# A change to a kernel

A Trainium2 kernel in raw Bass. Each change is traced through the code before it is run; then its result is given, and at the end why.

## The inputs

From the reference program:

~~~python
D_MODEL = 1024
BATCH = 1
SEQ = 256
DEPTH = 1
D_MIX = D_MODEL
ATT_HEADS = 8
ATT_HEAD_DIM = 64
ATT_WIDTH = ATT_HEADS * ATT_HEAD_DIM
DILATED_PATTERNS = ((128, 1), (512, 4), (2048, 16))
Q_BLOCK = 128
ROPE_THETA = 10000.0
GLA_HEADS = 4
GLA_KEY_DIM = 64
GLA_VAL_DIM = 128
GLA_KEY_WIDTH = GLA_HEADS * GLA_KEY_DIM
GLA_VAL_WIDTH = GLA_HEADS * GLA_VAL_DIM
GLA_GATE_RANK = 16
GLA_GATE_NORMALIZER = 16.0
GLA_CHUNK = 64
IN_SPLITS = (ATT_WIDTH, ATT_WIDTH, ATT_WIDTH, GLA_KEY_WIDTH, GLA_KEY_WIDTH,
             GLA_VAL_WIDTH, GLA_VAL_WIDTH, GLA_GATE_RANK)
D_IN = sum(IN_SPLITS)
N_EXPERTS = 32
TOP_K = 4
D_FF = D_MODEL
SWIGLU_LIMIT = 7.0
SWIGLU_ALPHA = 1.702
MOE_BLOCK = 128
NORM_EPS = 1e-6
N_MOD = 6
DN_HEADS = 4
DN_HEAD_DIM = 128
DN_WIDTH = DN_HEADS * DN_HEAD_DIM
DN_CONV = 4
DN_CHUNK = 64
MB_HEADS = 8
MB_HEAD_DIM = 64
MB_WIDTH = MB_HEADS * MB_HEAD_DIM
MB_BLOCK = 256
MB_TOPK = 3
MB_QCHUNK = 32
N_BRANCH = 2
DEPTH_3 = 2
CHUNK = 64
HGRN_BLOCK = 16
A_DK = 128
def setup_inputs(seed=0):
    out = dict(first_inputs(seed))
    for name, value in second_inputs(seed + 1).items():
        if name != "x":
            out[name + "_2"] = value
    for name, value in third_inputs(seed + 2).items():
        if name != "x":
            out[name + "_3"] = value
    return out
def setup_inputs(seed=0):
    import zlib
    import numpy as np
    out = dict(_drawn_inputs(seed))
    spreads = {}
    factors = {'b_gate': 2.745,
     'router_b': 2.98,
     'b_gate_up': 7.382,
     'b_down': 8.0,
     'g_post_ffn': 3.481,
     'g_pre_2': 5.869,
     'g_post_2': 8.0,
     'dn_norm_g_2': 8.0,
     'norm_mix_g_3': 6.987,
     'norm_ffn_g_3': 7.462,
     'hgrn_norm_g_3': 8.0,
     'odd_conv_b_3': 200.0,
     'odd_norm_g_3': 200.0,
     'ffn_conv_b_3': 8.0,
     'final_g_3': 21.263,
     'odd_conv_w_3': 3.844}
    for name, (base, spread) in spreads.items():
        noise = np.random.default_rng([zlib.crc32(name.encode()), seed]).standard_normal(out[name].shape)
        drawn = base * np.exp(spread * noise) if base else spread * noise
        out[name] = jnp.asarray(drawn.astype(out[name].dtype))
    for name, factor in factors.items():
        out[name] = (out[name] * factor).astype(out[name].dtype)
    return out
~~~

## The kernel

This version passes the check below. Parts that the changes do not touch are left out, as marked.

~~~python
from contextlib import ExitStack
import itertools
import numpy as np
import concourse.bass as bass
from concourse import mybir
ALU = mybir.AluOpType
ACT = mybir.ActivationFunctionType
F32 = mybir.dt.float32
U32 = mybir.dt.uint32
I32 = mybir.dt.int32
AX = mybir.AxisListType
ADD, SUB, MUL, MAX, MIN = ALU.add, ALU.subtract, ALU.mult, ALU.max, ALU.min
D = 1024
# ... lines 14 to 18 left out
def const_table():
# ... lines 20 to 43 left out
    half = 32
# ... lines 45 to 53 left out
    at, cols, n = {}, [], 0
    for name, v in c.items():
        v = np.ascontiguousarray(v, dtype=np.float32)
        at[name] = (n, n + v.shape[1])
        n += v.shape[1]
        cols.append(v)
    return at, np.concatenate(cols, axis=1)
# ... lines 61 to 89 left out
        self.sem, self.at, self.n = sem, at, 0
# ... lines 91 to 98 left out
    def name(self, *key):
        self.at.made[key] = (self.sem, self.n)
    def leave(self, *key):
        left = self.at.gone.setdefault(key, [])
        if (self.sem, self.n) not in left:
            left.append((self.sem, self.n))
class Banks:
    def __init__(self, ps, at, lo=0, hi=8):
        self.ps, self.at, self.lo, self.n, self.k = ps, at, lo, hi - lo, 0
# ... lines 108 to 130 left out
        self.slots, self.sems, self.at, self.k, self.turn = slots, sems, at, 0, list(range(n))
# ... lines 132 to 155 left out
    def tile(self, rows, n, *key):
        return self.slots[self.at.number("slot", *key)][:, 0:rows // 128 * n].rearrange("p (k n) -> p k n", n=n)
# ... lines 158 to 168 left out
def heads(ap, n):
    return ap.rearrange("p (h d) -> p h d", h=n)
def bc(ap, n):
    return ap.unsqueeze(1).broadcast_to([128, n, ap.shape[1]])
# ... lines 173 to 206 left out
        f.XN, f.HT = sb("XN", [128, 2, D], c=ph), sb("HT", [128, 8, 256], c=ph)
# ... lines 208 to 222 left out
        f.S = sb("S", [128, 4, 2, 128], c=ph)
    with ExitStack() as ph:
        f = m.moe = Mem()
        f.XN, f.HT = sb("XN2", [128, 2, D], c=ph), sb("HT2", [128, 8, 256], c=ph)
# ... lines 227 to 240 left out
        f.XN, f.HT = sb("XN3", [128, 2, D], c=ph), sb("HT3", [128, 8, 256], c=ph)
# ... lines 242 to 258 left out
        f.OT, f.MX = f.HT, sb("MX", [128, 8, 256], c=ph)
    with ExitStack() as ph:
        f = m.even = Mem()
        f.XN, f.HT = sb("XE3", [128, 2, D], c=ph), sb("HE3", [128, 8, 256], c=ph)
# ... lines 263 to 268 left out
        f.LK, f.OT = sb("LK", [128, 4, 384], c=ph), sb("OTE", [128, 8, 256], c=ph)
    m.ffn = []
    for layer in range(2):
# ... lines 272 to 278 left out
        f.XN, f.HT = sb("XO3", [128, 2, D], c=ph), sb("HO3", [128, 8, 256], c=ph)
        f.CO, f.CI = sb("COo", [128, 8, 256], c=ph), sb("CIo", [128, 4, 260], c=ph)
        f.VX, f.OG = sb("VX", [128, 2, 8, 129], c=ph), sb("OG", [128, 2, D], c=ph)
        f.E8, f.GBI, f.CCM = sb("E8", [8, 6, 256], c=ph), sb("GBI", [8, 2], c=ph), sb("CCM", [128, 2, 16], c=ph)
# ... lines 283 to 291 left out
        ps = ctx.enter_context(nc.psum_tensor("ps", [128, 8, 512], F32))
        sems = {x: ctx.enter_context(nc.semaphore(x)) for x in SEMS}
        slots = [ctx.enter_context(nc.semaphore(f"weights_in_slot_{i}")) for i in range(len(m.SLOTS))]
        counted = Marks([sems["psum_ready"]], None)
# ... lines 296 to 298 left out
            T, out, m, ps, sems, slots, at_c, Marks([sems["psum_ready"]], counted))
# ... lines 300 to 305 left out
def programs(T, out, m, ps, sems, slots, at_c, at):
    pe, act, dve, pool = (Tally(sems[x], at) for x in (
        "psum_ready", "scalar_written", "vector_written", "gpsimd_written"))
    bank = Banks(ps, at)
    begun = {}
    ring = Ring(m.SLOTS, slots, at, 4)
    X, MOD, GR, AC2, st, CT, VT, CS, EPSC = m.X, m.MOD, m.GR, m.AC2, m.st, m.CT, m.VT, m.CS, m.EPSC
    def C(name, a=0, b=None):
        lo, hi = at_c[name]
        return CT[:, lo + a:(hi if b is None else lo + b)]
    def V(name, j=0, k=1):
        return VT[:, VAT[name] + j:VAT[name] + j + k]
    ident, ones = C("ident"), C("ones")
# ... lines 319 to 324 left out
    def own(e, tally):
        if tally.n:
            e.wait_ge(*tally.now)
# ... lines 328 to 334 left out
    def half(j, *key):
        return bank(*key, j - j % 2)[:, j % 2 * 256:j % 2 * 256 + 256]
# ... lines 337 to 386 left out
        for k, ready in ((0, "half mod"), (4, "mod")):
# ... lines 388 to 396 left out
    def first_put_act(e, k):
        e.wait_ge(*at("first", "f", k))
        for j in range(k, k + 2):
            e.activation(m.first.HT[:, j, :], half(j, "first", "f"), ACT.Identity, bias=MOD[:, 0, j:j + 1],
                         scale=MOD[:, 1, j:j + 1]).then_inc(*act())
# ... lines 402 to 497 left out
    ROW_BEFORE, ROWS_LANDED, before, landed = {}, {}, None, 0
# ... lines 499 to 512 left out
    def ada_acc_dve(e, n, ks=range(8), lo=0):
        _, _, _, ccol, _, _, _ = ADA[n]
        i = SIDE[n]
        w = ring.tile(1024, 512, "ada", n)
        if ks[0] == 0:
            e.wait_ge(*at("w", "ada", n))
            if n == 0:
                e.wait_ge(*at("cs"))
            if BEFORE[n] is not None:
                e.wait_ge(*at("ada summed", BEFORE[n]))
        for k in ks:
            acc = AC2[:, 2 * i + k % 2, lo:]
            c = CS[:, ccol + k:ccol + k + 1]
            if k < 2:
                e.tensor_scalar(acc, w[:, k, lo:], c, None, MUL).then_inc(*dve())
            else:
                own(e, dve)
                e.scalar_tensor_tensor(out=acc, in0=w[:, k, lo:], scalar=c, in1=acc, op0=MUL, op1=ADD).then_inc(*dve())
        if ks[-1] < 7:
            return
        dve.leave("w", "ada", n)
        own(e, dve)
        e.tensor_tensor(AC2[:, 2 * i, lo:], AC2[:, 2 * i, lo:], AC2[:, 2 * i + 1, lo:], ADD).then_inc(*dve("ada acc", n))
        if ADA[n][0] == "row":
            own(e, dve)
            e.wait_ge(sems["rows_landed"], ROWS_LANDED[n])
            j = ADA[n][4]
            e.tensor_tensor(AC2[0:1, 2 * i, :], AC2[0:1, 2 * i, :], m.ROW[0:1, 512 * j:512 * j + 512], ADD).then_inc(
                *dve("ada acc", n))
    def ada_sum_pe(e, n):
        kind, _, _, _, j, rest, _ = ADA[n]
        i = SIDE[n]
        b = bank.take(e, "ada", n)
        e.wait_ge(*at("ada acc", n))
        if kind == "cols":
            for f in range(4):
                ins = e.matmul(b[:, f:f + 1], AC2[:, 2 * i, cols(f)], ones[:, 0:1], start=True, stop=True,
                               skip_group_check=True)
        elif kind == "moe":
            rows = slice(64 * (j % 2), 64 * (j % 2) + 64)
            for k in range(8):
                ins = e.matmul(b[rows, k:k + 1], AC2[:, 2 * i, :].rearrange("q (p k) -> q k p", k=8)[:, k, :], ones[:, 0:1],
                               start=True, stop=True, skip_group_check=True)
        else:
            ins = e.matmul(b, ones, AC2[:, 2 * i, :], start=True, stop=True, skip_group_check=True)
        ins.then_inc(*pe("ada summed", n))
# ... lines 559 to 579 left out
    def ada_put_dve(e, n):
# ... lines 581 to 650 left out
    def turned_act(e, tag, dst, n, scale=None, shift=None):
# ... lines 652 to 664 left out
    def turned_dve(e, tag, dst, n, scale=None, shift=None):
# ... lines 666 to 678 left out
    def features(e, tag):
        e.wait_ge(*at(tag, "act"))
        e.wait_ge(*at(tag, "dve"))
# ... lines 682 to 686 left out
    def feats_pe(e, tag, wkey, w, n, HT, hook=None, after_=0):
        e.wait_ge(*at("w", *wkey))
        for j in range(0, n, 2):
            b = bank.take(e, tag, j)
            for i in range(2):
                ins = feat_pe(e, b[:, i * 256:i * 256 + 256], w, (j + i) * 128, 128, HT)
                if hook is not None and j + i == after_:
                    hook(e)
            ins.then_inc(*pe(tag, j))
        pe.leave("w", *wkey)
    def first_feats_pe(e, stage, tag, wkey, HT, t, hook=None):
# ... lines 698 to 715 left out
    def tok_pe(e, out_, w, c, n, HT, t, k0=0, start=True, stop=True):
# ... lines 717 to 721 left out
    def toks_pe(e, tag, wkey, w, HT):
        e.wait_ge(*at("w", *wkey))
        for t in range(2):
            b = bank.take(e, tag, t)
            tok_pe(e, b, w, 0, 512, HT, t).then_inc(*pe(tag, t))
        pe.leave("w", *wkey)
# ... lines 728 to 732 left out
    def copy_feats_act(e, tag, n, put):
        for j in range(n):
            if j % 2 == 0:
                e.wait_ge(*at(tag, j))
            put(j, half(j, tag)).then_inc(*act(tag, "out"))
            if j % 2:
                act.leave("bank", tag, j - 1)
    def out_part_pe(e, tag, OT, hf, t, ks=range(8)):
        w = ring.tile(1024, 512, tag, hf, 0)
        new, done = (tag, hf, t) not in begun, begun.get((tag, hf, t), 0) + len(ks) == 8
        begun[(tag, hf, t)] = begun.get((tag, hf, t), 0) + len(ks)
        b = bank.take(e, tag, hf, t, hold=True) if new else bank(tag, hf, t)
        if t == 0 and new:
            e.wait_ge(*at("w", tag, hf, 0))
        ins = tok_pe(e, b, w[:, ks[0]:ks[-1] + 1, :], 0, 512, OT, t, ks[0], new, done)
        if done:
            ins.then_inc(*pe(tag, hf, t))
# ... lines 750 to 756 stand in the diff
        else:
            order = [(0, t, s) for s in range(n) for t in range(2)] + [(1, 0, 0), (1, 1, 0)]
            order += [(1, t, s) for t in range(2) for s in range(1, n)]
        for hf, t, s in order:
            rows, k0 = parts[s]
            w = ring.tile(rows, 512, tag, hf, s)
# ... lines 763 to 768 stand in the diff
                hook(e)
                ins = tok_pe(e, b, w[:, h:, :], 0, 512, OT, t, k0 + h, False, True)
            else:
                ins = tok_pe(e, b, w, 0, 512, OT, t, k0, s == 0, s == n - 1)
            if s == n - 1:
                ins.then_inc(*pe(tag, hf, t))
                bank.drop(tag, hf, t)
            elif t:
                ins.then_inc(*pe())
            if t:
                pe.leave("w", tag, hf, s)
# ... lines 780 to 784 left out
    def squares_act(e, base, t, hf, src, scratch, *to):
        e.activation(scratch, src, ACT.Square, accum_out=st[:, base + 2 * hf + t:base + 2 * hf + t + 1]).then_inc(
            *(act(to[0], "squares", t, hf) if to else act()))
        if hf == 0:
            own(e, act)
            e.activation(st[:, base + 4 + t:base + 5 + t], st[:, base + t:base + t + 1], ACT.Identity, bias=EPSC[:, :],
                         scale=1.0 / D).then_inc(*act())
# ... lines 792 to 796 left out
        for hf in range(2):
# ... lines 798 to 803 left out
        for hf in range(2):
# ... lines 805 to 809 left out
    def norm_turn_pe(e, f, tag, t):
        for hf in range(2):
            b = bank.take(e, tag, "n", t, hf)
            e.wait_ge(*at(tag, "xn", t, hf))
            for j in range(4):
                ins = e.transpose(b[:, cols(j)], f.XN[:, t, cols(4 * hf + j)], ident)
            ins.then_inc(*pe(tag, "n", t, hf))
# ... lines 817 to 841 left out
        for hf, t in ((0, 0), (1, 0)) if by_token else ((0, 0), (0, 1), (1, 0)):
# ... lines 843 to 869 left out
        for hf in range(2):
# ... lines 871 to 874 left out
        for hf, t in parts:
# ... lines 876 to 880 left out
        for hf in ((1,) if len(parts) == 3 else (0, 1)):
# ... lines 882 to 895 left out
    def post_norm_act(e, o, scratch, f, tag, slot, parts=((0, 0), (0, 1), (1, 0))):
        root_table_act(e)
        for hf, t in parts:
            post_part_act(e, o, scratch, hf, t)
        x_squares_act(e, f, tag, 0)
        for hf in ((1,) if len(parts) == 3 else (0, 1)):
# ... lines 902 to 953 left out
    def attention_dve(e, tag, f, mask, PT, O, step=None):
        for t in range(2):
            nk, c0 = 128 * (t + 1), 0 if t == 0 else 128
            mx = f.att_m
# ... lines 958 to 1085 left out
    def first_pe(e):
# ... lines 1087 to 1090 left out
        toks_pe(e, "q1", ("q1",), ring.tile(1024, 512, "q1"), F1.HT)
# ... lines 1092 to 1098 left out
        toks_pe(e, "k1", ("k1",), ring.tile(1024, 512, "k1"), F1.HT)
# ... lines 1100 to 1102 left out
        toks_pe(e, "v1", ("v1",), ring.tile(1024, 512, "v1"), F1.HT)
# ... lines 1104 to 1106 left out
        feats_pe(e, "qk1", ("qk1",), ring.tile(1024, 512, "qk1"), 4, F1.HT)
# ... lines 1108 to 1181 left out
    def turned_half_act(e, name, t, k0, scale=1.0):
        e.wait_ge(*at(name, t))
        e.activation(F1.HT[:, k0:k0 + 4, cols(t)], bank(name, t).rearrange("p (k q) -> p k q", k=4), ACT.Copy,
                     scale=scale).then_inc(*act(name, "out", t))
# ... lines 1186 to 1196 left out
        e.activation(bb, bb, ACT.Exp, scale=-1.0).then_inc(*act())
# ... lines 1198 to 1202 left out
        e.activation(qd, bb, ACT.Exp, scale=1.0 / 16).then_inc(*act("exp qd"))
        e.activation(ki, bb, ACT.Exp, scale=-1.0 / 16).then_inc(*act("exp ki"))
        e.wait_ge(*at("ke diff"))
        e.activation(ke, ke, ACT.Exp, scale=1.0 / 16).then_inc(*act("exp ke"))
# ... lines 1207 to 1361 left out
    def before(x, n=1):
# ... lines 1363 to 1420 left out
    def gather_act(e, x):
        i, old = side(x), before(x, 2 if x[0] == "pair" else 1)
        after(e, old, "gu", 3)
        for k in range(0, 8, 4):
            e.wait_ge(*at(x, "xe", k))
            for j in range(4):
                e.activation(FM.XE[:, i, k + j, :], bank(x, "xe", k)[:, cols(j)], ACT.Identity, bias=MOD[:, 2, k + j:k + j + 1],
                             scale=MOD[:, 3, k + j:k + j + 1]).then_inc(*act(x, "xe out"))
# ... lines 1429 to 1507 left out
        for hf in range(2):
# ... lines 1509 to 1524 left out
        for hf in range(2):
# ... lines 1526 to 1573 left out
    def more_gather_act(e, x, j):
        e.wait_ge(*at(x, "xe", j, 0))
        for k in range(8):
            e.activation(XM(j)[:, k, :], bank(x, "xe", j, 0)[:, 64 * k:64 * k + 64], ACT.Identity, bias=MOD[:, 2, k:k + 1],
                         scale=MOD[:, 3, k:k + 1]).then_inc(*wide["act"](x, "xe out", j))
# ... lines 1579 to 1841 left out
        bank.user = list(gu_bank.user) + list(bank2.user)
# ... lines 1843 to 1873 left out
    def moe_dve(e):
# ... lines 1875 to 1915 left out
        mx = FM.mxc
# ... lines 1917 to 1941 left out
    F2 = m.second
    wi2 = T["w_in_2"][0]
    SG = [GR[:, g:g + 2, :].rearrange("p b (j t) -> p b j t", j=4) for g in (0, 3)]
# ... lines 1945 to 1948 left out
    W5, W6 = ([F2.XN[:, t, h * 512:h * 512 + 512] for t in range(2)] for h in range(2))
# ... lines 1950 to 1952 left out
        for hf in range(2):
# ... lines 1954 to 1970 left out
        for hf in range(2):
# ... lines 1972 to 2010 left out
    def turn_heads_act(e, name, t, k0, scale=1.0):
        e.wait_ge(*at(name, t))
        e.activation(F2.OT[:, k0:k0 + 4, cols(t)], bank(name, t).rearrange("p (k q) -> p k q", k=4), ACT.Copy,
                     scale=scale).then_inc(*act(name, "out"))
# ... lines 2015 to 2122 left out
    def inverse_dve(e, t, s):
        p, tok = F2.per[t], cols(t)
        W = (W5[t], W6[t])
        def left(i):
# ... lines 2127 to 2129 left out
            e.tensor_tensor(heads(W[i % 2], 4), heads(p.aT[:, :], 4), bc(C(f"H{2 << i}"), 4), MUL).then_inc(*dve("left", t, i))
        if s == 0:
            e.tensor_tensor(heads(W5[t], 4), bc(C("U64"), 4), ex(F2.BG[:, t, 4:8], 128), MUL).then_inc(*dve())
            e.tensor_tensor(heads(W6[t], 4), bc(ident, 4), ex(F2.BG[:, t, 0:4], 128), MUL).then_inc(*dve("d in", t))
        if s == 1:
            e.wait_ge(*at("dr", t))
            e.wait_ge(*at("eR", t))
            e.tensor_tensor(heads(W5[t], 4), heads(bank("dr", t), 4), ex(F2.GC[:, t, 0, :], 128), SUB).then_inc(*dve())
# ... lines 2138 to 2157 stand in the diff
            own(e, dve)
            e.tensor_tensor(p.qk[:, :], bank("dq", t), W5[t], MUL).then_inc(*dve())
            dve.leave("bank", "dq", t)
            e.wait_ge(*at("dkv", t))
            e.tensor_tensor(heads(p.kb, 4), heads(bank("dkt", t), 4), ex(F2.GC[:, t, 1, :], 128), MUL).then_inc(*dve())
            e.tensor_tensor(heads(p.kg[:, :], 4), heads(bank("dkt", t), 4), ex(F2.GC[:, t, 2, :], 128), MUL).then_inc(*dve())
            dve.leave("bank", "dkt", t)
            e.tensor_tensor(heads(p.vb[:, :], 4), heads(bank("dvt", t), 4), ex(F2.BG[:, t, 0:4], 128), MUL).then_inc(*dve())
# ... lines 2166 to 2171 left out
        if 4 <= s < 13 and s % 2 == 0:
            i = (s - 4) // 2
            if i < 4:
                e.wait_ge(*at("dT", t, i))
                e.tensor_tensor(p.T[:, :], p.T[:, :], bank("dT", t, i), SUB).then_inc(*dve("T", t, i + 1))
                dve.leave("bank", "dT", t, i)
            e.wait_ge(*at("dV", t, i))
            e.tensor_tensor(p.U[:, :], p.U[:, :], bank("dV", t, i), SUB).then_inc(*dve("U", t, i + 1))
# ... lines 2180 to 2235 left out
    def attended_piece_pe(e, s):
        if s in (0, 5, 7):
            ada_sum_pe(e, {0: 23, 5: 24, 7: 25}[s])
        sg_piece_pe(e, s)
# ... lines 2240 to 2247 stand in the diff
        for t in range(2):
            b = bank.take(e, "zd", t)
# ... lines 2250 to 2255 left out
        for g, name in ((0, "qm"), (1, "km")):
            ada_sum_pe(e, 19 + g)
            feats_pe(e, name, (name,), ring.tile(1024, 512, name), 4, F2.HT)
# ... lines 2259 to 2266 left out
        for n, name in ((21, "vm"), (22, "zm")):
            ada_sum_pe(e, n)
            toks_pe(e, name, (name,), ring.tile(1024, 512, name), F2.HT)
# ... lines 2270 to 2277 left out
        for s in range(2, 14):
# ... lines 2279 to 2287 left out
            if s == 10:
                ada_sum_pe(e, 28)
# ... lines 2290 to 2297 left out
        e.wait_ge(*at(("hn2", 1), "out"))
        turn_heads_pe(e, "heads2 turned", 1, 0)
# ... lines 2300 to 2309 stand in the diff
        features(e, "second")
        for g in range(3):
# ... lines 2312 to 2316 left out
            copy_feats_act(e, ("cv", g), 4, lambda j, p: e.activation(F2.CI[i][:, j, 3:259], p, ACT.Copy))
# ... lines 2318 to 2326 left out
        e.activation(sp, sp, ACT.Exp, scale=-1.0).then_inc(*act())
# ... lines 2328 to 2330 left out
        e.activation(F2.AD[:, 0:4], F2.AD[:, 0:4], ACT.Exp).then_inc(*act("bg", "softplus"))
# ... lines 2332 to 2418 left out
    def second_dve(e):
# ... lines 2420 to 2497 left out
        for hf in range(2):
            for j in range(4):
                if j % 2 == 0:
                    e.wait_ge(*at(("proj", 2 * hf), j))
                e.tensor_tensor(F2.MX[:, 4 * hf + j, :], half(j, ("proj", 2 * hf)), SG[hf][:, 0, j, :], MUL).then_inc(*dve())
                if j % 2:
# ... lines 2504 to 2510 stand in the diff
    wie = T["even_w_in_3"][0]
# ... lines 2512 to 2522 left out
    def even_pool(e):
        ada_step_pool(e, 30)
        ada_step_pool(e, 32)
        for i, L in enumerate(LEVELS):
            if L:
# ... lines 2528 to 2531 left out
                e.tensor_tensor(heads(KL, 4)[:, :, cols(0)], FE.ka[:, :, cols(0)], FE.lf[:, :, cols(0)], MUL).then_inc(
# ... lines 2533 to 2535 left out
    PIECES_AFTER = ((4,), (5, 6), (7,), (8,), (9,), (10,), (11,), ())
# ... lines 2537 to 2548 left out
    def even_piece_act(e, s):
        name, i = (("eqb", s), ("ekb", s - 4))[s // 4] if s < 8 else (("evb", "eia", "ega")[s // 2 - 4], s % 2)
        e.wait_ge(*at(name, i))
        b = bank(name, i)
        if s >= 8:
            to = {"evb": FE.vb, "eia": FE.ia, "ega": FE.ga}[name]
            e.activation(to[:, i, :], b, ACT.Silu if name == "ega" else ACT.Copy).then_inc(*act(name, "out", i))
        elif name == "eqb":
            e.activation(FE.qb[:, i, :], b[:, 0:256], ACT.Copy, scale=float(128 ** -0.5)).then_inc(*act(name, "out"))
        else:
            e.activation(FE.kb[:, i, :], b[:, 0:256], ACT.Copy).then_inc(*act(name, "out"))
        act.leave("bank", name, i)
# ... lines 2561 to 2615 left out
    def even_turn_act(e, t):
        e.wait_ge(*at("OTe", t, 0))
        for k in range(2):
            e.activation(FE.OT[:, k, cols(t)], bank("OTe", t, 0)[:, cols(k)], ACT.Copy, scale=V("hgrn_norm_g_3", k)).then_inc(
                *act("OTe", "act", t))
        act.leave("bank", "OTe", t, 0)
    def even_turn_dve(e, t):
        e.wait_ge(*at("OTe", t, 2))
        for k in range(2):
            e.tensor_scalar(FE.OT[:, 2 + k, cols(t)], bank("OTe", t, 2)[:, cols(k)], V("hgrn_norm_g_3", 2 + k), None, MUL).then_inc(
                *dve("OTe", "dve", t))
        dve.leave("bank", "OTe", t, 2)
# ... lines 2628 to 2638 stand in the diff
                ada_sum_pe(e, 32)
            for s in PIECES_AFTER[i]:
# ... lines 2641 to 2662 left out
        for hf, t in ((0, 0), (1, 0), (0, 1)):
# ... lines 2664 to 2677 left out
        enter_pe(e, m.ffn[0], "ffn0", ("fa", 0, 0), ("fa", 0, 0))
        end(pe, "pe", "even")
    def even_act(e):
        features(e, "even")
        copy_feats_act(e, "eqa", 4, lambda j, p: e.activation(FE.qa[:, j, :], p, ACT.Copy))
        copy_feats_act(e, "elf", 4, lambda j, p: e.activation(FE.lf[:, j, :], p, ACT.Copy))
        own(e, act)
        bcu = flat4(FE.bcu)
        e.activation(flat4(FE.ka), flat4(FE.lf), ACT.Sigmoid, scale=-1.0).then_inc(*act("eka"))
        e.activation(bcu, flat4(FE.lf), ACT.Abs).then_inc(*act())
        own(e, act)
# ... lines 2689 to 2701 stand in the diff
                e.activation(heads(FE.Q1[:, :], 4), FE.bcu[:, :, 128:256], ACT.Exp).then_inc(*act("K1Q1 exp"))
            if i == 3:
# ... lines 2704 to 2712 left out
            if i == 4:
                own(e, act)
# ... lines 2715 to 2722 stand in the diff
        e.activation(FE.S0[:, :], bank("eS0"), ACT.Copy).then_inc(*act("eS0", "out"))
        act.leave("bank", "eS0")
        even_piece_act(e, 12)
        for hd in range(4):
            e.wait_ge(*at("ev", hd))
            e.activation(FE.OT[:, 4 + hd, :], bank("ev", hd)[:, 0:256], ACT.Copy).then_inc(*act("ev", "out"))
            act.leave("bank", "ev", hd)
        even_piece_act(e, 13)
# ... lines 2731 to 2810 left out
    FFN_ADA = (range(34, 40), range(40, 42))
    FFN_PARTS = ((1024, 0), (1024, 8), (768, 16))
    def ffn_sync(e, layer):
        w = T["ffn_w_in_3"][layer]
        for c, name in ((0, "fa"), (FFN, "fg")):
            for g, n in GROUPS:
                ring.load(e, w[:, c + 512 * g:c + 512 * g + 128 * n], 1024, 128 * n, name, layer, g)
                if name == "fa" and g < len(FFN_ADA[layer]):
                    ada_load(e, FFN_ADA[layer][g])
        out_sync(e, ("outf", layer), T["ffn_w_out_3"][layer], FFN_PARTS)
    def ffn_pe(e, layer):
        f, tag = m.ffn[layer], f"ffn{layer}"
        first_feats_pe(e, tag, ("fa", layer, 0), ("fa", layer, 0), f.HT, 1)
# ... lines 2824 to 2839 stand in the diff
        e.wait_ge(*at("cf cleared", layer))
        for g, n in GROUPS:
# ... lines 2842 to 2845 left out
            af = f.A[:, 4 * g:4 * g + n, :].rearrange("p j t -> p (j t)")
            e.activation(af, af, ACT.Gelu_apprx_tanh).then_inc(*act("gelu", layer, g))
        if layer == 0:
            gated_norm_act(e, m.odd, "odd", 5)
        end(act, "act", tag)
    def ffn_dve(e, layer, grslot):
        f, tag = m.ffn[layer], f"ffn{layer}"
        e.memset(f.CI[:, :, :, 0:2], 0.0).then_inc(*dve("cf cleared", layer))
# ... lines 2854 to 2859 stand in the diff
                ada_put_dve(e, 41)
            e.wait_ge(*at(("fa", layer, g), "out"))
            for j in range(n):
                i = 4 * g + j
                cw, ci, o = 66 * layer + i, f.CI[:, g % 2], f.A[:, i, :]
                e.tensor_scalar(o, ci[:, j, 0:256], V("ffn_conv_w_3", cw), V("ffn_conv_b_3", 22 * layer + i), MUL, ADD).then_inc(
                    *dve())
                for k in (1, 2):
# ... lines 2868 to 2882 stand in the diff
            gated_norm_dve(e, ("outf", 0), grslot, m.odd, "odd", 5, by_token=False)
        end(dve, "dve", tag)
    FO = m.odd
# ... lines 2886 to 2892 left out
        for hf in range(2):
            ring.load(e, wio[:, 1024 + 512 * hf:1536 + 512 * hf], 1024, 512, "ov", hf)
        for hf in range(2):
            ring.load(e, wio[:, 2048 + 512 * hf:2560 + 512 * hf], 1024, 512, "og", hf)
        out_sync(e, "outo", T["odd_w_out_3"][0], ((1024, 0),))
    def odd_pool(e):
        e.memset(FO.GP[:, :], 0.0).then_inc(*pool("gate parts", "cleared"))
# ... lines 2900 to 2904 left out
        hf, t = s // 2, s % 2
# ... lines 2906 to 2916 left out
    def odd_heads_pe(e, g):
        for k in range(4 * g, 4 * g + 4, 2):
            b = bank.take(e, "OTo", k)
            for t in range(2):
                e.wait_ge(*at(("hno", g, t), "out"))
                for j in range(2):
                    ins = e.transpose(b[:, j * 256 + t * 128:j * 256 + t * 128 + 128], FO.O[:, t, cols(k + j)], ident)
            ins.then_inc(*pe("OTo", k))
    def og_piece_act(e, s):
        hf, t = s // 2, s % 2
# ... lines 2927 to 2929 left out
    def odd_gates_pe(e):
        b = bank.take(e, "gates")
        e.wait_ge(*at("gate parts", "out"))
# ... lines 2933 to 2936 left out
    def odd_pe(e):
        first_feats_pe(e, "odd", ("oqk", 0), ("oqk", 0), FO.HT, 1)
        w = ring.tile(1024, 16, "gates")
        e.wait_ge(*at("w", "gates"))
        b = bank.take(e, "gate parts")
# ... lines 2942 to 2955 stand in the diff
                b = bank.take(e, "mcm", hd)
# ... lines 2957 to 2971 left out
            if g == 0:
                e.wait_ge(*at(("ov", 1), "out"))
            for t in range(2):
                for i in range(0, 4, 2):
                    b = bank.take(e, "mo", g, t, i)
                    for j in range(2):
                        hd = 4 * g + i + j
                        for k in range(t + 1):
                            c = t * 128 if k == 0 else 256
# ... lines 2981 to 2993 stand in the diff
            if g:
# ... lines 2995 to 2997 left out
                e.activation(BS, BS, ACT.Exp, scale=-1.0).then_inc(*act())
# ... lines 2999 to 3012 stand in the diff
            e.activation(wf, wf, ACT.Exp, scale=-1.0).then_inc(*act("W exp", g))
            og_piece_act(e, 2 * g)
            for t in range(2):
                for i in range(0, 4, 2):
                    e.wait_ge(*at("mo", g, t, i))
                    if (g, t, i) != (0, 0, 0):
# ... lines 3019 to 3035 stand in the diff
        e.wait_ge(*at(("oqk", g), "out"))
        for j in range(4):
            i = 4 * g + j
            e.tensor_scalar(FO.CO[:, i, :], FO.CI[:, j, 0:256], V("odd_conv_w_3", i), V("odd_conv_b_3", i), MUL, ADD).then_inc(
                *dve())
            for k in range(1, 4):
                own(e, dve)
                e.scalar_tensor_tensor(out=FO.CO[:, i, :], in0=FO.CI[:, j, k:k + 256], scalar=V("odd_conv_w_3", 8 * k + i),
                                       in1=FO.CO[:, i, :], op0=MUL, op1=ADD).then_inc(*dve("oconv", g))
    def odd_dve(e):
# ... lines 3046 to 3049 left out
        e.wait_ge(*at("gate parts"))
        e.wait_ge(*at("gate parts", "cleared"))
        for q in range(0, 128, 32):
            e.tensor_copy(FO.GP[q:q + 16, :], bank("gate parts")[q:q + 16, 0:256]).then_inc(*dve("gate parts", "out"))
# ... lines 3054 to 3061 left out
        e.scalar_tensor_tensor(out=LF_, in0=LF_, scalar=0.0, in1=BS, op0=MIN, op1=SUB).then_inc(*dve())
# ... lines 3063 to 3065 left out
        e.tensor_tensor(IG, IG, BS, SUB).then_inc(*dve())
        own(e, dve)
# ... lines 3068 to 3077 stand in the diff
            for i in range(4):
                hd = 4 * g + i
                e.wait_ge(*at("mcm", hd))
                b = bank("mcm", hd)
                e.tensor_scalar(FO.W[:, i, 0:256], b[:, 0:256], FO.CCM[:, 0, hd:hd + 1], 0.0, SUB, MAX).then_inc(*dve())
                e.tensor_scalar(FO.W[:, i, 256:384], b[:, 128:256], FO.CCM[:, 1, hd:hd + 1], 0.0, SUB, MAX).then_inc(*dve("W in", g))
                dve.leave("bank", "mcm", hd)
            e.wait_ge(*at("W exp", g))
            for c0 in (0, 256):
                e.tensor_tensor(FO.W[:, :, c0:c0 + 128], FO.W[:, :, c0:c0 + 128], bc(C("UF"), 4), MUL).then_inc(*dve())
# ... lines 3088 to 3094 left out
            if g == 0:
                e.wait_ge(*at("ccm", "exp"))
            for t in range(2):
                for i in range(0, 4, 2):
# ... lines 3099 to 3102 left out
                    e.tensor_tensor(dn, dn, FO.CCM[:, t, 8 + h0:8 + h0 + 2], MAX).then_inc(*dve())
                    own(e, dve)
                    e.reciprocal(dn, dn).then_inc(*dve())
                    own(e, dve)
                    e.tensor_tensor(heads(FO.O[:, t, h0 * 128:h0 * 128 + 256], 2), bv[:, :, 0:128], ex(dn, 128), MUL).then_inc(
# ... lines 3108 to 3123 stand in the diff
        e.dma_start(m.GB[:, :], T["final_g_3"].rearrange("(a d) -> a d", a=1).broadcast_to([128, D])).then_inc(
            sems["final_gain_landed"], 16)
    def final_act(e):
        root_table_act(e)
        for t in range(2):
            x_squares_act(e, m.ffn[1], "final", t)
# ... lines 3130 to 3134 left out
        for hf in range(2):
# ... lines 3136 to 3236 left out
~~~

## The check

Each version is built for the chip and then run in the instruction-level simulator with its race detector on. The run must end, and the outputs must be finite and agree with the reference within bounds. A version can fail by a data race, a semaphore race, a deadlock, NaN or inf, wrong values, a read of memory that it has not written, or a refusal by the build. The simulator fills memory that was never written with NaN and refuses most reads of bytes that still belong to an earlier tile.

## Change 1, to the kernel above

~~~diff
--- before.py
+++ after.py
@@ -750,7 +750,7 @@
             bank.drop(tag, hf, t)
             if t:
                 pe.leave("w", tag, hf, 0)
-    def out_pe(e, tag, parts, OT, hook=None):
+    def out_pe(e, tag, parts, OT, hook=None, ready=None):
         n = len(parts)
         if n == 1:
             order = [(hf, t, 0) for t in range(2) for hf in range(2)]
@@ -763,6 +763,8 @@
             b = bank(tag, hf, t) if s else bank.take(e, tag, hf, t, hold=True)
             if t == 0:
                 e.wait_ge(*at("w", tag, hf, s))
+            if ready is not None and (hf, t) == (0, 0):
+                ready(e, s)
             if hook is not None and (hf, t, s) == order[-1]:
                 h = rows // 256
                 tok_pe(e, b, w[:, 0:h, :], 0, 512, OT, t, k0, s == 0, False)
@@ -2138,20 +2140,21 @@
             dve.leave("bank", "dr", t)
             own(e, dve)
             e.tensor_scalar(W5[t], W5[t], 0.0, None, MIN).then_inc(*dve("d diff", t))
+            e.tensor_tensor(heads(W6[t], 4), heads(bank("db", t), 4), bc(C("SU64"), 4), MUL).then_inc(*dve())
+            dve.leave("bank", "db", t)
+            own(e, dve)
+            e.wait_ge(*at("dkq", t))
+            e.tensor_tensor(W6[t], bank("dk", t), W6[t], MUL).then_inc(*dve())
+            dve.leave("bank", "dk", t)
+            own(e, dve)
+            e.tensor_tensor(heads(p.Y[:, :], 4), heads(W6[t], 4), bc(C("H1"), 4), MUL).then_inc(*dve())
         if s == 2:
             e.wait_ge(*at("d exp", t))
-            e.tensor_tensor(heads(W6[t], 4), heads(W5[t], 4), bc(C("SU64"), 4), MUL).then_inc(*dve())
-            own(e, dve)
-            e.tensor_tensor(W6[t], W6[t], bank("db", t), MUL).then_inc(*dve())
-            dve.leave("bank", "db", t)
-            own(e, dve)
-            e.wait_ge(*at("dkq", t))
-            e.tensor_tensor(p.aT[:, :], bank("dk", t), W6[t], MUL).then_inc(*dve())
-            dve.leave("bank", "dk", t)
-            own(e, dve)
-            e.tensor_tensor(heads(W6[t], 4), heads(p.aT[:, :], 4), bc(C("H1"), 4), MUL).then_inc(*dve())
-            own(e, dve)
-            e.tensor_tensor(heads(p.U[:, :], 4), bc(ident, 4), heads(W6[t], 4), SUB).then_inc(*dve("U", t, 0))
+            own(e, dve)
+            e.tensor_tensor(p.Y[:, :], p.Y[:, :], W5[t], MUL).then_inc(*dve())
+            own(e, dve)
+            e.tensor_tensor(heads(p.U[:, :], 4), bc(ident, 4), heads(p.Y[:, :], 4), SUB).then_inc(*dve("U", t, 0))
+            e.tensor_tensor(p.aT[:, :], W6[t], W5[t], MUL).then_inc(*dve())
         if s == 3:
             own(e, dve)
             e.tensor_tensor(heads(W5[t], 4), heads(W5[t], 4), bc(C("U64"), 4), MUL).then_inc(*dve())
@@ -2240,8 +2243,8 @@
     def second_pe(e):
         first_feats_pe(e, "second", ("cv", 0), ("cv0",), F2.HT, 1)
         for g in (1, 2):
+            feats_pe(e, ("cv", g), (f"cv{g}",), ring.tile(1024, 512, f"cv{g}"), 4, F2.HT)
             ada_sum_pe(e, 15 + g)
-            feats_pe(e, ("cv", g), (f"cv{g}",), ring.tile(1024, 512, f"cv{g}"), 4, F2.HT)
         ada_sum_pe(e, 18)
         w = ring.tile(1024, 520, "zd")
         e.wait_ge(*at("w", "zd"))
@@ -2300,10 +2303,15 @@
         e.wait_ge(*at("heads2 turned", "out"))
         for i in (0, 2):
             feats_pe(e, ("proj", i), ("proj", i), ring.tile(512, 512, "proj", i), 4, F2.OT[:, 0:4, :])
-        e.wait_ge(*at("mx"))
-        out_pe(e, "out2", ((1024, 0),), F2.MX)
+        e.wait_ge(*at("mx", 0))
+        out_part_pe(e, "out2", F2.MX, 0, 0, range(4))
+        e.wait_ge(*at("mx", 1))
+        out_part_pe(e, "out2", F2.MX, 0, 0, range(4, 8))
+        out_part_pe(e, "out2", F2.MX, 1, 0)
+        out_part_pe(e, "out2", F2.MX, 0, 1)
+        out_part_pe(e, "out2", F2.MX, 1, 1)
+        ada_sum_pe(e, 29)
         norm_turn_pe(e, m.even, "even", 0)
-        ada_sum_pe(e, 29)
         enter_pe(e, m.even, "even", "eqa", ("eqa",))
         end(pe, "pe", "second")
     def second_act(e):
@@ -2504,7 +2512,7 @@
                     dve.leave("bank", ("proj", 2 * hf), j - 1)
             mx = F2.MX[:, 4 * hf:4 * hf + 4, :]
             own(e, dve)
-            e.tensor_tensor(mx, mx, SG[hf][:, 1, :, :], ADD).then_inc(*dve("mx"))
+            e.tensor_tensor(mx, mx, SG[hf][:, 1, :, :], ADD).then_inc(*dve("mx", hf))
         post_norm_dve(e, "out2", 2, m.even, "even", 3, parts=((0, 0), (1, 0)), early=True)
         end(dve, "dve", "second")
     FE = m.even
@@ -2628,11 +2636,9 @@
     def even_pe(e):
         first_feats_pe(e, "even", "eqa", ("eqa",), FE.HT, 1)
         ada_sum_pe(e, 30)
-        feats_pe(e, "elf", ("elf",), ring.tile(1024, 512, "elf"), 4, FE.HT)
+        feats_pe(e, "elf", ("elf",), ring.tile(1024, 512, "elf"), 4, FE.HT, lambda e: ada_sum_pe(e, 31), 1)
         for s in range(4):
             even_piece_pe(e, s)
-            if s == 0:
-                ada_sum_pe(e, 31)
         for i in range(8):
             level_pe(e, i)
             if i == 0:
@@ -2689,13 +2695,13 @@
         e.activation(bcu, bcu, ACT.Exp, scale=-1.0).then_inc(*act())
         own(e, act)
         e.activation(bcu, bcu, ACT.Ln, bias=1.0).then_inc(*act("e softplus"))
-        for s in range(4):
-            even_piece_act(e, s)
         lk, zs = LK.rearrange("p h t -> p (h t)"), flat4(FE.ZS)
         for i, L in enumerate(LEVELS):
             if L:
                 e.wait_ge(*at("differences", i))
                 e.activation(flat4(FE.lf), flat4(FE.lf), ACT.Exp).then_inc(*act("decay", i))
+            for s in PIECES_AFTER[i - 1] if i else range(4):
+                even_piece_act(e, s)
             if i == 1:
                 e.wait_ge(*at("K1 diff"))
                 e.activation(FE.K1[:, :], FE.K1[:, :], ACT.Exp).then_inc(*act())
@@ -2715,8 +2721,6 @@
                 e.activation(lk, lk, ACT.Exp, scale=-1.0).then_inc(*act())
                 own(e, act)
                 e.activation(lk, lk, ACT.Ln, bias=1.0).then_inc(*act("z softplus"))
-            for s in PIECES_AFTER[i]:
-                even_piece_act(e, s)
         e.wait_ge(*at("A in"))
         e.activation(zs, zs, ACT.Exp).then_inc(*act("A exp"))
         e.wait_ge(*at("eS0"))
@@ -2824,16 +2828,19 @@
         for i, (name, (g, n)) in enumerate(itertools.product(("fa", "fg"), GROUPS)):
             if i == 0:
                 continue
-            if i <= len(FFN_ADA[layer]):
+            if i < 5 and i <= len(FFN_ADA[layer]):
                 ada_sum_pe(e, FFN_ADA[layer][i - 1])
             key = (name, layer, g)
             feats_pe(e, key, key, ring.tile(1024, 128 * n, *key), n, f.HT)
-        e.wait_ge(*at("fglu", layer))
+            if layer == 0 and name == "fg" and g < 2:
+                ada_sum_pe(e, 38 + g)
+        def ready(e, s):
+            e.wait_ge(*at("fglu", layer, 2 * s + 1))
         if layer == 0:
-            out_pe(e, ("outf", 0), FFN_PARTS, f.A, lambda e: norm_turn_pe(e, m.odd, "odd", 0))
+            out_pe(e, ("outf", 0), FFN_PARTS, f.A, lambda e: norm_turn_pe(e, m.odd, "odd", 0), ready)
             enter_pe(e, m.odd, "odd", ("oqk", 0), ("oqk", 0))
         else:
-            out_pe(e, ("outf", 1), FFN_PARTS, f.A)
+            out_pe(e, ("outf", 1), FFN_PARTS, f.A, None, ready)
         end(pe, "pe", tag)
     def ffn_act(e, layer):
         f, tag = m.ffn[layer], f"ffn{layer}"
@@ -2854,6 +2861,8 @@
         for g, n in GROUPS:
             if g == 0:
                 ada_acc_dve(e, FFN_ADA[layer][0])
+            elif layer == 0 and g == 5:
+                ada_acc_dve(e, 39)
             elif g < len(FFN_ADA[layer]):
                 ada_step_dve(e, FFN_ADA[layer][g])
             elif layer == 1 and g == 2:
@@ -2868,15 +2877,15 @@
                     own(e, dve)
                     e.scalar_tensor_tensor(out=o, in0=ci[:, j, k:k + 256], scalar=V("ffn_conv_w_3", cw + 22 * k), in1=o, op0=MUL,
                                            op1=ADD).then_inc(*dve("fconv", layer, g))
-        if layer == 0:
-            ada_put_dve(e, 39)
         for g, n in GROUPS:
+            if layer == 0 and g in (2, 3):
+                ada_put_dve(e, 36 + g)
             e.wait_ge(*at("gelu", layer, g if g else 5))
             for j in range(n):
                 if j % 2 == 0:
                     e.wait_ge(*at(("fg", layer, g), j))
                 o = f.A[:, 4 * g + j, :]
-                e.tensor_tensor(o, o, half(j, ("fg", layer, g)), MUL).then_inc(*dve("fglu", layer))
+                e.tensor_tensor(o, o, half(j, ("fg", layer, g)), MUL).then_inc(*dve("fglu", layer, g))
                 if j % 2:
                     dve.leave("bank", ("fg", layer, g), j - 1)
         if layer == 0:
@@ -2942,14 +2951,14 @@
         quarters_pe(e, b[:, 0:256], 16, lambda k: w[:, k, :], lambda k: FO.HT[:, k, :]).then_inc(*pe("gate parts"))
         pe.leave("w", "gates")
         feats_pe(e, ("oqk", 1), ("oqk", 1), ring.tile(1024, 512, "oqk", 1), 4, FO.HT, odd_gates_pe, 2)
+        toks_pe(e, ("ov", 0), ("ov", 0), ring.tile(1024, 512, "ov", 0), FO.HT)
         b = bank.take(e, "ccm")
         e.wait_ge(*at("igcm"))
         for t in range(2):
             e.transpose(b[:, 16 * t:16 * t + 8], IG[:, cols(t)], ident[0:8, 0:8])
             ins = e.transpose(b[:, 16 * t + 8:16 * t + 16], NMX[:, cols(t)], ident[0:8, 0:8])
         ins.then_inc(*pe("ccm"))
-        for hf in range(2):
-            toks_pe(e, ("ov", hf), ("ov", hf), ring.tile(1024, 512, "ov", hf), FO.HT)
+        toks_pe(e, ("ov", 1), ("ov", 1), ring.tile(1024, 512, "ov", 1), FO.HT)
         for g in range(2):
             for i in range(4):
                 hd = 4 * g + i
@@ -2981,13 +2990,33 @@
                             ins = e.matmul(b[:, 129 * j:129 * j + 129], FO.W[:, i + j, c:c + 128], FO.VX[:, k, hd, :],
                                            start=k == 0, stop=k == t, skip_group_check=True)
                     ins.then_inc(*pe("mo", g, t, i))
+        odd_heads_pe(e, 0)
         og_piece_pe(e, 3, range(4, 8))
-        for g in range(2):
-            odd_heads_pe(e, g)
-        features(e, "OTo")
-        out_pe(e, "outo", ((1024, 0),), FO.HT, lambda e: norm_turn_pe(e, m.ffn[1], "ffn1", 0))
+        e.wait_ge(*at("OTo", 0, "act"))
+        e.wait_ge(*at("OTo", 0, "dve"))
+        for hf, t in ((0, 0), (1, 0), (0, 1)):
+            out_part_pe(e, "outo", FO.HT, hf, t, range(4))
+        odd_heads_pe(e, 1)
+        out_part_pe(e, "outo", FO.HT, 1, 1, range(4))
+        e.wait_ge(*at("OTo", 1, "act"))
+        e.wait_ge(*at("OTo", 1, "dve"))
+        for hf, t in ((0, 0), (1, 0), (0, 1)):
+            out_part_pe(e, "outo", FO.HT, hf, t, range(4, 8))
+        out_part_pe(e, "outo", FO.HT, 1, 1, range(4, 7))
+        norm_turn_pe(e, m.ffn[1], "ffn1", 0)
+        out_part_pe(e, "outo", FO.HT, 1, 1, range(7, 8))
         enter_pe(e, m.ffn[1], "ffn1", ("fa", 1, 0), ("fa", 1, 0))
         end(pe, "pe", "odd")
+    def heads_turned_act(e, g):
+        e.wait_ge(*at("OTo", 4 * g))
+        for j in range(4 * g, 4 * g + 2):
+            e.activation(FO.HT[:, j, :], half(j, "OTo"), ACT.Copy, scale=V("odd_norm_g_3", j)).then_inc(*act("OTo", g, "act"))
+        act.leave("bank", "OTo", 4 * g)
+    def heads_turned_dve(e, g):
+        e.wait_ge(*at("OTo", 4 * g + 2))
+        for j in range(4 * g + 2, 4 * g + 4):
+            e.tensor_scalar(FO.HT[:, j, :], half(j, "OTo"), V("odd_norm_g_3", j), None, MUL).then_inc(*dve("OTo", g, "dve"))
+        dve.leave("bank", "OTo", 4 * g + 2)
     def odd_act(e):
         e.wait_ge(*at("oci cleared"))
         for g in range(2):
@@ -2999,14 +3028,14 @@
                 own(e, act)
                 e.activation(BS, BS, ACT.Ln, bias=1.0).then_inc(*act("o softplus"))
             copy_feats_act(e, ("oqk", g), 4, lambda j, p: e.activation(FO.CI[:, j, 3:259], p, ACT.Copy))
-            if g:
-                e.wait_ge(*at("ccm", "in"))
-                e.activation(FO.CCM[:, :, 8:16], FO.CCM[:, :, 8:16], ACT.Exp).then_inc(*act("ccm", "exp"))
             e.wait_ge(*at("oconv", g))
             cof = FO.CO[:, 4 * g:4 * g + 4, :].rearrange("p j t -> p (j t)")
             e.activation(cof, cof, ACT.Silu).then_inc(*act("oqk", "silu"))
         for hf in range(2):
             copy_toks_act(e, ("ov", hf), lambda t, p: e.activation(FO.VX[:, t, 4 * hf:4 * hf + 4, 0:128], heads(p, 4), ACT.Copy))
+            if hf == 0:
+                e.wait_ge(*at("ccm", "in"))
+                e.activation(FO.CCM[:, :, 8:16], FO.CCM[:, :, 8:16], ACT.Exp).then_inc(*act("ccm", "exp"))
         wf = FO.W[:, :, :].rearrange("p i t -> p (i t)")
         for g in range(2):
             e.wait_ge(*at("W in", g))
@@ -3019,17 +3048,14 @@
                         e.wait_ge(*at("mo out", *[(g, t, 0), (g, t - 1, 2), (g - 1, 1, 2)][0 if i else 1 if t else 2]))
                     bv = bank("mo", g, t, i)[:, 0:258].rearrange("p (j c) -> p j c", j=2)
                     e.activation(FO.dn[:, 0:2], bv[:, :, 128], ACT.Abs).then_inc(*act("mo abs", g, t, i))
+            if g:
+                heads_turned_act(e, 0)
             og_piece_act(e, 2 * g + 1)
             for t in range(2):
                 e.wait_ge(*at("mo out", g, t, 2))
                 headnorm_act(e, ("hno", g, t), FO.O[:, t, half_of(g)], 4, FO.XN[:, t, half_of(g)],
                              st[:, 44 + 8 * g + 4 * t:48 + 8 * g + 4 * t])
-        for k in (0, 4):
-            e.wait_ge(*at("OTo", k))
-            for j in range(k, k + 2):
-                e.activation(FO.HT[:, j, :], half(j, "OTo"), ACT.Copy, scale=V("odd_norm_g_3", j)).then_inc(*act())
-            act.leave("bank", "OTo", k)
-        act.name("OTo", "act")
+        heads_turned_act(e, 1)
         gated_norm_act(e, m.ffn[1], "ffn1", 6)
         end(act, "act", "odd")
     def odd_conv_dve(e, g):
@@ -3068,10 +3094,11 @@
         e.tensor_tensor_scan(CM, ONE, IG, 0.0, MUL, MAX).then_inc(*dve())
         own(e, dve)
         e.scalar_tensor_tensor(out=NMX, in0=BS, scalar=-1.0, in1=CM, op0=MUL, op1=SUB).then_inc(*dve("igcm"))
+        odd_conv_dve(e, 1)
         e.wait_ge(*at("ccm"))
         e.tensor_copy(FO.CCM[:, :, :], bank("ccm")[:, 0:32].rearrange("p (t c) -> p t c", t=2)).then_inc(*dve("ccm", "in"))
         dve.leave("bank", "ccm")
-        odd_conv_dve(e, 1)
+        own(e, dve)
         for g in range(2):
             if g:
                 e.wait_ge(*at("mo", 0, 1, 2))
@@ -3108,16 +3135,13 @@
                         *dve("mo out", g, t, i))
                     dve.leave("bank", "mo", g, t, i)
             own(e, dve)
+            if g:
+                heads_turned_dve(e, 0)
             e.wait_ge(*at("og", "out", 2 * g + 1))
             for t in range(2):
                 headnorm_dve(e, ("hno", g, t), FO.O[:, t, half_of(g)], 4, FO.XN[:, t, half_of(g)],
                              st[:, 44 + 8 * g + 4 * t:48 + 8 * g + 4 * t], FO.OG[:, t, half_of(g)], FO.O[:, t, half_of(g)])
-        for k in (2, 6):
-            e.wait_ge(*at("OTo", k))
-            for j in range(k, k + 2):
-                e.tensor_scalar(FO.HT[:, j, :], half(j, "OTo"), V("odd_norm_g_3", j), None, MUL).then_inc(*dve())
-            dve.leave("bank", "OTo", k)
-        dve.name("OTo", "dve")
+        heads_turned_dve(e, 1)
         gated_norm_dve(e, "outo", 1, m.ffn[1], "ffn1", 6)
         end(dve, "dve", "odd")
     def final_pool(e):
~~~

### Trace

1. Hunks in order.
 - `out_pe` gains `ready`, called before the (0, 0) parts.
 - `inverse_dve`: the reads of banks "db" and "dk" move to s == 1, `p.Y` becomes scratch, and `aT` is written after the "U" mark.
 - `second_pe`: `ada_sum_pe(15 + g)` follows the cv features. `out2` is issued in parts on ("mx", 0) and ("mx", 1), and sum 29 precedes `norm_turn_pe`.
 - `second_dve`: the "mx" mark is named per half.
 - `even_pe`: sum 31 becomes a hook of the "elf" features with `after_` 1.
 - `even_act`: pieces come after the next level's decay.
 - ffn: sums 38 and 39 come later, with one "fglu" mark per group.
 - odd: "ccm" moves behind ("ov", 0), and the turned heads and `outo` are done in halves.

2. `ready`. A has 22 feature tiles, and FFN_PARTS covers tiles 0-7, 8-15 and 16-21. `2 * s + 1` gives groups 1, 3 and 5. With four tiles a group, and two in group 5, group 1 ends at tile 7, group 3 at 15 and group 5 at 21. The (0, 0) part of each s comes first in the printed order `for s in range(n) for t in range(2)`, and the half 1 parts come after every s. Each part's rows are therefore waited for.

3. `inverse_dve` values. Old: aT = dk * (exp * SU64 * db), U = ident - aT * H1. New: W6 = db * SU64 * dk, Y = W6 * H1, then Y *= exp, U = ident - Y, aT = W6 * exp. The products are equal. Each instruction reads one PSUM operand at most. Both Vector and PSUM placements are legal.

4. Does the later `aT` write escape a reader? The printed reader is `left`, on the same engine, and s == 3 opens with `own(e, dve)`, which covers the write after "U". Neither version prints an explicit wait on "db"; the new read follows `at("dr", t)` and `at("eR", t)`. Where PE marks db, and who else uses `p.Y`, is in left-out lines; nothing printed contradicts the move.

5. `out2`. The old order for n == 1 was (0,0), (1,0), (0,1), (1,1), and the new calls keep it. First call: `new` true, `begun` 4, not done; second: `bank(tag, hf, t)`, `start` false, 4 + 4 == 8 so done. Only the first part starts the bank. The weights are waited for at t == 0 and new. ("mx", hf) is put on the ADD that finishes half hf, behind `own(e, dve)`, so MX tiles 0-3 and 4-7 are each complete when read.

6. The "elf" hook. `feats_pe` runs j = 0: `ins = feat_pe(...)` for i = 0, no hook (0 is not 1). Then i = 1: `ins = feat_pe(...)`, and `j + i == after_` holds, so `ada_sum_pe(e, 31)` is issued. After the inner loop, `ins.then_inc(*pe(tag, j))`. Which instruction does that last line hold? The local `ins` of `feats_pe` is still the feature matmul, issued before the sum's matmuls.

7. Counts. Let PE's tally stand at N before j = 0. Inside the hook, `ins.then_inc(*pe("ada summed", 31))` is called first, so the name ("ada summed", 31) is recorded at N + 1. Then `pe("elf", 0)` is recorded at N + 2. In the queue, the feature matmul comes first and carries an increment; the sum's matmul comes second. The Trainium skill's TensorE page says matmuls start and complete in program order, so psum_ready reaches N + 1 when the elf matmul ends, and N + 2 only when sum 31 ends.

8. Is this different from the passing use of the hook? The odd call uses `odd_gates_pe` with `after_` 2: j = 2, i = 0. There i = 1 runs after the hook, `ins` is reassigned to a matmul issued after the gates, and the counts follow issue order. The default `after_` 0 behaves the same. Only an odd value of `after_` crosses them, and the value 1 is new.

9. Consequence. A wait on `at("ada summed", 31)` asks for N + 1, which the elf matmul meets. Sum 31 reads AC2 and writes bank ("ada", 31) with nothing ordering it before the waiter. Among its waiters are the put that reads the bank, and `e.wait_ge(*at("ada summed", BEFORE[n]))` in `ada_acc_dve`, which precedes overwriting AC2. The bank's reader would touch PSUM while TensorE may be writing it, which the Trainium skill's PSUM page describes as a collision.

10. Could a later wait cover it? A reader behind ("elf", 0) at N + 2, such as one behind "eka" from ScalarE, would be ordered after sum 31. Where the put of 31 and the next accumulation stand in `even_dve` or `even_pool` is left out. The mark itself is wrong in any case, and safety would be by accident of that placement.

11. `even_act`. Pieces of level i - 1 now follow decay i; whether "differences" depends on banks held by those pieces is in left-out lines.

12. ffn sums. Layer 0: `i < 5` gives 34 to 37; after fg groups 0 and 1 come 38 and 39. DVE group 5 now does `ada_acc_dve(e, 39)` alone, and the puts are 38 and 39 at g == 2 and 3. For layer 1, i = 1 and 2 give 40 and 41. Every sum and put is still issued once.

13. odd. `heads_turned_*(0)` write HT tiles 0-3 while `og_piece_pe(e, 3, range(4, 8))` may still run. That piece reads tiles 4-7, and "OTo" 0 and 2 follow earlier PE reads in order. Tiles 4-7 are written only after "OTo" 4 and 6, behind that piece. `outo` (1, 1) runs 4 + 3 + 1 = 8 tiles, and done comes on the last. The CCM copy is followed by `own(e, dve)` before use. The three held banks, plus two for heads 1, leave room among eight.

14. Weighing. The moves in steps 2, 5, 12 and 13 close on printed lines. The crossed counts of steps 6 to 9 are certain; whether the detector meets an uncovered reader or AC2 writer rests on unseen placement, though hastening sum 31 suggests a waiter close by. The forecast is an unordered access around sum 31, a data race, ahead of any possible deadlock in the moved pieces.

Verdict before the run: it fails with a data race (chance of passing: 33 in 100).

### Result

The version failed with a data race.

~~~text
PsumBankConflict: PSUM bank conflict (core 0): DVE READ(ps) and the earlier PE WRITE(ps) both use PSUM bank 0, partitions 0-31, and nothing orders them: the earlier instruction is PE instruction #3705 and engine DVE is only synchronized with PE instructions through #3704.
Prior Instruction I-12477 :  PE Matmult wait:S[vector_written]>=2008 out=[dt.float32@ps_set:[[4096, 128], [1, 512]]] in=[dt.float32@AUX_12_set+1024:[[4096, 128], [1, 512]], dt.float32@tables_5_set+128:[[4736, 128], [1, 128]]] start_tensor_calc=True stop_tensor_calc=True tile_size=(128, 128) tile_position=(0, 0)  update:S[psum_ready]++1
Current Instruction I-25462 : DVE TensorCopy wait:S[psum_ready]>=1119 out=[dt.float32@GR_11_set+3584:[[5120, 128], [1, 512]]] in=[dt.float32@ps_set:[[4096, 128], [1, 512]]]  update:S[vector_written]++1
~~~

## Trying a fix

Steps 6 to 9 found it: PE #3705, reading AC2 (AUX_12), is likely sum 31; DVE's GR copy waits psum_ready>=1119, which covers only #3704, and reads bank 0. `feats_pe` must attach its increment before an odd-position hook; odd's `after_` 2 is unaffected.

~~~diff
--- before.py
+++ after.py
@@ -691,7 +691,8 @@
             for i in range(2):
                 ins = feat_pe(e, b[:, i * 256:i * 256 + 256], w, (j + i) * 128, 128, HT)
+                if i:
+                    ins.then_inc(*pe(tag, j))
                 if hook is not None and j + i == after_:
                     hook(e)
-            ins.then_inc(*pe(tag, j))
         pe.leave("w", *wkey)
     def first_feats_pe(e, stage, tag, wkey, HT, t, hook=None):
~~~

The pair's mark is now tallied before the hook at `i == 1`, so ("elf", 0) takes the first count and sum 31 the second, in issue order. Hooks at even positions keep their counts. No instruction or bank take moves. The remaining risk is a second fault in the `even_act`, ffn or odd hunks that this stop hid; the printed marks and bank holds of the ffn and odd hunks look consistent. Chance of passing: 77 in 100.

The patched version passed the check.

The run confirms the reordered counts in the simulator; the patched version was not run on a chip, and no hunk was tested alone. The patch cures the fault and gives up no overlap and no part of the change. By the code, an `after_` of 0 or 2 in `even_pe` would also keep the counts in the order of issue. "AC2 (AUX_12)" rests on a left-out line.

## Why change 1 failed

The deciding rule comes from the code: a Tally name is a count, so a wait on it covers its instruction only if no instruction with a later count can raise the semaphore before that instruction does. Before the change, sum 31 stood after `even_piece_pe(e, 0)`, outside any pair of feature matmuls, so no count was pending around it.

A chip could be harmed too: the wait can pass before the sum lands, giving stale data, or a read overlapping the write, which the PSUM page calls a `PSUM_COLLISION` error. Not run on a chip.

The trace in hindsight. The forecast was right, and steps 6 to 8 decided it. Step 8's contrast with `odd_gates_pe` holds: the patched version leaves that call alone and changes the counts only where the hook comes after a pair's second matmul.

The result settles the doubt in steps 9 and 10: an uncovered reader does exist, and the message reports that reader, not an overwrite of AC2.

Steps 4, 10 and 11 rested on left-out lines, as did the parts of step 13 about `og_piece_pe` and the banks, and the count of puts in step 12, which needs the body of `ada_step_dve`. Step 14 was therefore wrong to say that the moves in steps 12 and 13 close on printed lines. The patched version keeps the other hunks, so those doubts close for the check only.

To carry over. When other counts of the same semaphore are taken between issuing an instruction and attaching that instruction's increment, compare the order of the counts with the order in which the instructions complete. Where a hook in a loop takes them, run the loop for the exact hook position, here odd against even `after_`.
